# A change to a kernel

A Trainium2 kernel in raw Bass. Each change is traced through the code before it is run; then its result is given, and at the end why.

## The inputs

From the reference program:

~~~python
D_MODEL = 2048
BATCH = 1
SEQ = 256
DEPTH = 1
EPS = 1e-6
NSA_HEAD_DIM = 128
NSA_HEADS = D_MODEL // 256
NSA_KV_GROUPS = 2
NSA_HPG = NSA_HEADS // NSA_KV_GROUPS
NSA_WIDTH = NSA_HEADS * NSA_HEAD_DIM
NSA_KV_WIDTH = NSA_KV_GROUPS * NSA_HEAD_DIM
CMP_BLOCK = 32
CMP_STRIDE = 16
SLC_BLOCK = 64
SLC_TOPK = 16
WINDOW = 512
Q_BLOCK = 128
SEL_BIG = 1e6
RWKV_HEAD_DIM = 64
RWKV_HEADS = D_MODEL // 128
RWKV_WIDTH = RWKV_HEADS * RWKV_HEAD_DIM
W_RANK = 64
A_RANK = 64
G_RANK = 160
LNX_EPS = 64e-5
NSA_COLS = NSA_WIDTH + 6 * NSA_KV_WIDTH + 3 * NSA_HEADS
RWKV_COLS = 3 * RWKV_WIDTH + W_RANK + A_RANK + G_RANK
IN_COLS = NSA_COLS + RWKV_COLS
MIX_WIDTH = NSA_WIDTH + RWKV_WIDTH
MEM_TOKENS = 256
MEM_HEADS = 4
MEM_HEAD_DIM = D_MODEL // MEM_HEADS
N_GROUPS = 4
EXPERTS_PER_GROUP = 8
N_EXPERTS = N_GROUPS * EXPERTS_PER_GROUP
TOP_K_INNER = 2
EXPERT_FF = 256
kernel_name = "hymba_nsa_rwkv7_hiermoe_layer"
~~~

The reference program's inputs, by name, type and shape:

~~~text
x: float32 [1, 256, 2048]
mem: float32 [1, 256, 2048]
ln1_g: float32 [1, 2048]
w_in: float32 [1, 2048, 5944]
cmp_pos_k: float32 [1, 32, 128]
cmp_w1_k: float32 [1, 4096, 128]
cmp_w2_k: float32 [1, 128, 128]
cmp_pos_v: float32 [1, 32, 128]
cmp_w1_v: float32 [1, 4096, 128]
cmp_w2_v: float32 [1, 128, 128]
nsa_norm_g: float32 [1, 1024]
rwkv_mu: float32 [1, 3360]
rwkv_w0: float32 [1, 1024]
rwkv_w_up: float32 [1, 64, 1024]
rwkv_a0: float32 [1, 1024]
rwkv_a_up: float32 [1, 64, 1024]
rwkv_g_up: float32 [1, 160, 1024]
rwkv_k_k: float32 [1, 1024]
rwkv_k_a: float32 [1, 1024]
rwkv_r_k: float32 [1, 16, 64]
rwkv_lnx_g: float32 [1, 1024]
rwkv_lnx_b: float32 [1, 1024]
w_out: float32 [1, 2048, 2048]
ln_mem_g: float32 [1, 2048]
ln2_g: float32 [1, 2048]
wq_mem: float32 [1, 2048, 2048]
wk_mem: float32 [1, 2048, 2048]
wv_mem: float32 [1, 2048, 2048]
wo_mem: float32 [1, 2048, 2048]
ln3_g: float32 [1, 2048]
router_group_w: float32 [1, 2048, 4]
router_group_b: float32 [1, 4]
router_expert_w: float32 [1, 2048, 32]
router_expert_b: float32 [1, 32]
moe_w_gate: float32 [1, 32, 2048, 256]
moe_w_up: float32 [1, 32, 2048, 256]
moe_w_down: float32 [1, 32, 256, 2048]
lnf_g: float32 [2048]
~~~

## The kernel

This version passes the check below. Parts that the changes do not touch are left out, as marked.

~~~python
from contextlib import ExitStack
import concourse.bass as bass
from concourse import mybir
F32 = mybir.dt.float32
F32R = mybir.dt.float32r
I32 = mybir.dt.int32
ALU = mybir.AluOpType
ACT = mybir.ActivationFunctionType
AX = mybir.AxisListType
P = 128
T, D = 256, 2048
NT = T // P
NC = D // P
EPS = 1e-6
HD = 128
NH, NG = 8, 2
CMP, STRIDE = 32, 16
NCMP = (T - CMP) // STRIDE + 1
KAPPA = 0.6065306597126334
LNX_EPS = 64e-5
CH = 64
NCH = T // CH
CHUNKS = (slice(0, CH), slice(CH, 2 * CH))
NGRP = 4
NSA_COLS = 2584
RW = 1024
MH, MHD = 4, 512
NGR, EPG, NE, FF = 4, 8, 32, 256
CAP = P
UC = 256
RING = 4
MRAW = 3
SPLITS = 3
BIG = -1e30
class Progress:
    def __init__(self, sem, steps):
        self.sem, self.steps, self.n = sem, list(steps), 0
        self.value = {k: i + 1 for i, k in enumerate(self.steps)}
        assert len(self.value) == len(self.steps)
    def at(self, key):
        return self.sem, self.value[key]
    def mark(self, key):
        assert self.steps[self.n] == key, (self.steps[self.n], key)
        self.n += 1
        return self.sem, 1
def decoder_layer(nc, x_in, mem, ln1_g, w_in, cmp_pos_k, cmp_w1_k, cmp_w2_k, cmp_pos_v, cmp_w1_v,
# ... lines 47 to 51 left out
    with ctx:
        def sem(name):
            return ctx.enter_context(nc.semaphore(name))
        ARENA = 52992
        FIXED = 25280
        arenas = [ctx.enter_context(nc.sbuf_tensor("arena_fixed", [P, FIXED], F32)),
                  ctx.enter_context(nc.sbuf_tensor("arena_phases", [P, ARENA - FIXED], F32))]
        arena_base = nc.sbuf_base - 4 * ARENA
        def over(name, at, *dims, dtype=F32R):
            return nc.alloc_sbuf_tensor_at(name, [P, *dims], dtype, offset=arena_base + 4 * at)
        small_i = ctx.enter_context(nc.sbuf_tensor("small_i", [P, 128], I32))
        class Region:
            def __init__(self, start, end):
                self.at, self.end = start, end
# ... lines 66 to 79 left out
        UN = NC * UC
# ... lines 81 to 97 left out
        MEM_SLOT = 3
# ... lines 99 to 119 left out
        CR = r1.take(2, 2, 2, T)
        BK = r1.take(2, 2, T)
        BKt = r1.take(2, 2, 2, P)
        Vh = r1.take(2, 2, 2, P)
        AK = r1.take(2, 4, 2, P)
        AB = r1.take(2, 4, 2, P)
        XI = concatT[:, 0:4, :].rearrange("p (a b) (c d) -> p a (b c) d", a=2, c=2)
        XT = concatT[:, 4:8, :].rearrange("p (a b) (c d) -> p a (b c) d", a=2, c=2)
        AM = r1.take(2, 4, P)
        Ps = BK.rearrange("p a b (c d) -> p a (b c) d", c=2)
        S = r1.take(2, 2, CH)
# ... lines 131 to 163 left out
        HU = UN // 2
# ... lines 165 to 173 left out
        r5.at = -(-r5.at // 8) * 8
        def take_over(name, *dims):
            v = over(name, r5.at, *dims)
            r5.take(*dims)
            return v
# ... lines 179 to 182 left out
        G = take_over("gather_onehots", NT, P)
# ... lines 184 to 186 left out
        def raw_gu(j):
            return raw[:, j, :].rearrange("p (g c n) -> p g c n", g=2, n=FF)
        def raw_half(j, hf):
            if j == 2:
                return raw[:, j, hf * HU:hf * HU + HU]
            return raw_gu(j)[:, :, hf * (NC // 4):hf * (NC // 4) + NC // 4, :]
        def split_half(i, part, j):
            v = spl[i][:, part, :]
            return v if j == 2 else v.rearrange("p (c g n) -> p g c n", g=2, n=FF)
# ... lines 196 to 216 left out
        count_i = ctx.enter_context(nc.sbuf_tensor("visit_counts", [P, 4], I32))
        def slot(s):
            return ring[:, s, :]
        def unit_kc(s):
            return slot(s).rearrange("p (c n) -> p c n", n=UC)
# ... lines 222 to 224 left out
        def col(i):
            return prm[:, i:i + 1]
        bank = [ctx.enter_context(nc.psum_tensor(f"bank{i}", [P, 512], F32)) for i in range(8)]
        def b2(i, n=2):
            return bank[i][:, :].rearrange("p (a b) -> p a b", a=n)
        win = w_in[0].rearrange("(c p) n -> p c n", p=P)
        R0 = NSA_COLS
        units = []
        def wcols(w, c0):
            return w[:, :, c0:c0 + UC]
# ... lines 235 to 237 left out
        def rkv(g):
            for j in range(3):
                units.append((("rkv", g, j), win, R0 + j * RW + g * UC))
# ... lines 241 to 269 left out
        LOOPS = (("wout", w_out[0]), ("wq", wq_mem[0]), ("wo", wo_mem[0]))
        NLU = D // UC
        n_before = loop_first + NLU * len(LOOPS)
        assert index["mem"] % RING == MEM_SLOT
        NLT = NLU * len(LOOPS)
# ... lines 275 to 277 left out
        def full(u):
            return ring_full[u % RING], 16 * (u // RING + 1)
# ... lines 280 to 286 left out
        dve_self, act_self, pool_self = sem("dve_self"), sem("act_self"), sem("pool_self")
        class Chain:
            def __init__(self, eng, s):
                self.eng, self.s, self.n = eng, s, 0
            def __call__(self, ins):
                self.n += 1
                ins.then_inc(self.s, 1)
                self.eng.wait_ge(self.s, self.n)
# ... lines 295 to 297 left out
        TOKMAJOR = {("vs", 0), ("vw", 0)} | {("mv", i) for i in range(8)}
# ... lines 299 to 302 left out
        dve_c = Progress(sem("dve_params"), ["prm", "mixm", "gds"])
        act_c = Progress(sem("act_params"), ["tm"])
        LV = range(1, 6)
        pe_rw = Progress(sem("pe_rwkv"), [
            k for g in range(NGRP) for k in
            [("wa", g), ("ss", g), ("bon", g), ("tr", g), ("G", g, 0), ("G", g, 1)]
            + [k for lv in LV for k in [("P", g, lv, 0), ("P", g, lv, 1), ("X", g, lv, 0), ("X", g, lv, 1)]]
            + [k for c in range(NCH) for k in [("Z", g, c), ("U", g, c), ("Y", g, c)]]
            + [("mean", g), ("g", g)]])
        act_rw = Progress(sem("act_rwkv"), [
            k for g in range(NGRP) for k in
            [("th", g), ("exp", g), ("sq1", g), ("trb", g)]
            + [("Ps", g, lv, tt) for lv in LV for tt in range(2)]
            + [("Zs", g, c) for c in range(NCH)] + [("ys", g), ("sq2", g)]])
        dve_rw = Progress(sem("dve_rwkv"), [
            k for g in range(NGRP) for k in
            [("mix", g), ("kx2", g), ("D", g), ("ssm", g), ("bon", g), ("hat", g), ("Vh", g), ("G", g, 0),
             ("G", g, 1)]
            + [("X", g, lv, tt) for lv in LV for tt in range(2)]
            + [k for c in range(NCH) for k in
               ([("Us", g, c), ("S", g, c)] if c < NCH - 1 else [("Us", g, c)])]
            + [("yc", g), ("ve", g), ("out", g)]])
        pool_rw = Progress(sem("pool_rwkv"), [
            k for g in range(NGRP) for k in
            [("X0", g, 0), ("X0", g, 1)] + [("AM", g, lv, tt) for lv in LV for tt in range(2)]])
        NORMS = ("n1", "nm", "na", "n2", "n3")
        fills = {k: (4 if k == "na" else 8) for k in NORMS}
        act_n = Progress(sem("act_norm"), [k for n in NORMS + ("nf",) for k in [(n, "sq"), (n, "sqrt")]])
        dve_n = Progress(sem("dve_norm"), [k for n in NORMS for k in
                                           [(n, "var"), (n, "xn")] + [(n, "out", f) for f in range(fills[n])]]
                         + [("nf", "var"), ("nf", "out")])
        pe_n = Progress(sem("pe_norm"), [(n, f) for n in NORMS for f in range(fills[n])])
        HT = [(h, tt) for h in range(NH) for tt in range(NT)]
        NHT = len(HT)
        pe_a = Progress(sem("pe_nsa"), ["h", "kv"] + [
            k for i in range(NHT + 2) for k in
            ([("s", i)] if i < NHT else []) + ([("t", i - 1)] if 0 < i <= NHT else [])
            + ([("o", i - 2)] if i > 1 else [])])
        dve_a = Progress(sem("dve_nsa"), ["cube", "gelu", "kcmp"] + [
            k for i in range(NHT + 1) for k in
            ([("m", i)] if i < NHT else []) + ([("p", i - 1)] if i > 0 else [])])
        act_a = Progress(sem("act_nsa"), ["hc", "th"] + [
            k for i in range(NHT + 2) for k in
            ([("e", i)] if i < NHT else []) + ([("t", i - 1)] if 0 < i <= NHT else [])
            + ([("o", i - 2)] if i > 1 else [])])
        pool_a = Progress(sem("pool_nsa"), ["blk"])
        pe_loop = sem("pe_loop")
        loop_full = [sem(f"loop_raw_full{i}") for i in range(2)]
        loop_hi, loop_lo = sem("loop_hi"), sem("loop_lo")
# ... lines 352 to 364 left out
        BH = 6
        def half_unit(E, off):
            return off if E is None else BH * E + 4 + off
        def loads_of(E, off):
            return 1 if E is None else E + (2 if off < 4 else 1)
# ... lines 370 to 377 left out
        def freed(u):
            key = units[u][0]
            if key == "x":
                return pe_n.at(("n1", 7))
            if key == "mem":
                return pe_n.at(("nm", 7))
            if key in ("w1k", "w1v"):
                return pe_a.at("h")
            return pe_proj.at(u)
        FILLS = [26, 4, 4, 4, 3, 3] + [2] * 20 + [2] * 12 + [4]
        FILL2 = 11
        def bc(ap, *shape):
            return ap.broadcast_to([ap.shape[0], *shape])
        def flat(ap):
            return ap.rearrange("p a b -> p (a b)")
        block = ctx.enter_context(nc.Block())
        @block.sync
        def _(sp):
            def load(u):
                key, src, c0 = units[u]
                if key == "pad":
                    return
                if u >= RING and units[u - RING][0] != "pad":
                    sp.wait_ge(*freed(u - RING))
                s = u % RING
# ... lines 403 to 437 left out
            def load_up(g):
                if g:
                    sp.wait_ge(*pe_rw.at(("g", g - 1)))
                cs = slice(g * 256, g * 256 + 256)
                sp.dma_start(wup[0:64, :], rwkv_w_up[0, :, cs]).then_inc(s_up, 16)
                sp.dma_start(aup[0:64, :], rwkv_a_up[0, :, cs]).then_inc(s_up, 16)
                sp.dma_start(gup[:, 0, :], rwkv_g_up[0, 0:P, cs]).then_inc(s_up, 16)
                sp.dma_start(gup[0:32, 1, :], rwkv_g_up[0, P:, cs]).then_inc(s_up, 16)
# ... lines 446 to 469 left out
                def load_looped(i, s):
                    sp.wait_ge(loop_lo, 4 * i + 2 * (NLU * n + s - 1))
                    sp.dma_start(unit_kc(s), wv_[:, :, bass.ds((2 * i + s) * UC, UC)]).then_inc(loop_full[s], 16)
# ... lines 473 to 484 left out
            def moe_load(expert, j):
                if j < 2:
                    for gu, src in enumerate((moe_w_gate, moe_w_up)):
                        w = src[0, bass.ds(expert, 1)].rearrange("e (p c) n -> p (e c) n", p=P)
                        sp.dma_start(raw_gu(j)[:, gu], w[:, j * (NC // 2):j * (NC // 2) + NC // 2, :])\
                            .then_inc(moe_full[j], 16)
                else:
                    w = moe_w_down[0, bass.ds(expert, 1)]
                    sp.dma_start(raw[:, j, :].rearrange("p (c n) -> p c n", n=D),
                                 w.rearrange("e (c p) n -> p (e c) n", p=P)).then_inc(moe_full[j], 16)
            def moe_split(n):
                sp.wait_ge(dve_lo, n)
            def moe_body(E, gate_up, down):
                moe_split(BH * E)
                moe_load(gate_up, 0)
                moe_split(BH * E + 2)
                moe_load(gate_up, 1)
                moe_split(BH * E + 4)
                moe_load(down, 2)
# ... lines 504 to 528 left out
        def _(pe):
            def project(u, m):
# ... lines 531 to 542 left out
                if key in TOKMAJOR:
                    mm = pe.matmul(b[:, half * UC:half * UC + UC], hT[:, c, half * P:half * P + P], w[:, c, :],
                                   start=st, stop=en)
                elif key == "misc" and half == 0:
                    mm = pe.matmul(b[:, 0:T], w[:, c, 0:P], hT[:, c, :], start=st, stop=en)
                elif key == "misc":
                    mm = pe.matmul(b[0:64, T:2 * T], w[:, c, P:P + 64], hT[:, c, :], start=st, stop=en)
                elif key == "misc2" and half == 0:
                    mm = pe.matmul(b[0:32, 0:T], w[:, c, 32:64], hT[:, c, :], start=st, stop=en)
                elif key == "misc2":
# ... lines 553 to 566 left out
            def norm_transposes(name, src, nf):
                pe.wait_ge(*dve_n.at((name, "xn")))
                for f in range(nf):
                    tt, c4 = divmod(f, nf // 2)
                    if f >= 4:
                        pe.wait_ge(*dve_n.at((name, "out", f - 4)))
                    for j in range(4):
                        cc = 4 * c4 + j
                        mm = pe.transpose(bank[4 + f % 4][:, j * P:j * P + P], src[:, tt, cc * P:cc * P + P], ident)
                    mm.then_inc(*pe_n.mark((name, f)))
# ... lines 577 to 585 left out
            for g in range(NGRP):
                fl = fill_of[g]
                cur, at = [0], iter(FILLS)
                def gap(n=None):
                    n = next(at) if n is None else n
                    for _ in range(n):
                        if cur[0] < 32 * len(fl):
                            u, m = fl[cur[0] // 32], cur[0] % 32
                            project(u, m)
                            cur[0] += 1
# ... lines 596 to 603 left out
                for pi in range(2):
                    mm = pe.matmul(bank[3][:, pi * T:pi * T + T], aup[0:64, pi * P:pi * P + P], wad[0:64, 1, :],
                                   start=True, stop=True)
                mm.then_inc(*pe_rw.mark(("wa", g)))
                gap()
                pe.wait_ge(*dve_rw.at(("kx2", g)))
                pe.matmul(bank[4][:, :], bd64, tG.rearrange("p a b -> p (a b)"), start=True, stop=True)\
                  .then_inc(*pe_rw.mark(("ss", g)))
                gap()
                pe.wait_ge(*dve_rw.at(("bon", g)))
                pe.matmul(bank[5][:, :], bd64, tD.rearrange("p a b -> p (a b)"), start=True, stop=True)\
                  .then_inc(*pe_rw.mark(("bon", g)))
                gap()
                pe.wait_ge(*dve_rw.at(("hat", g)))
# ... lines 618 to 622 left out
                for tt in range(NT):
                    for pi in range(2):
                        mm = pe.transpose(bank[2][:, (2 * tt + pi) * P:(2 * tt + pi) * P + P],
                                          z[:, 4 + pi, tt * P:tt * P + P], ident)
                mm.then_inc(*pe_rw.mark(("tr", g)))
                gap()
                for tt in range(NT):
# ... lines 630 to 632 left out
                    else:
                        pe.wait_ge(*dve_rw.at(("G", g, 0)))
                    for j in range(2):
                        for h in range(4):
                            pi, q = divmod(h, 2)
                            mm = pe.matmul(b2(2 + 2 * (1 - j) + pi)[:, q, :].rearrange("p (a b) -> p a b", a=2),
                                           BK[:, j, pi, tt * P:tt * P + P], CR[:, pi, q, :, tt * P:tt * P + P],
                                           start=True, stop=True)
                    for h in range(4):
                        pi, q = divmod(h, 2)
                        mm = pe.matmul(bank[6][:, h * P:h * P + P], CR[:, pi, q, 0, tt * P:tt * P + P],
                                       BK[:, 0, pi, tt * P:tt * P + P], start=True, stop=True)
                    mm.then_inc(*pe_rw.mark(("G", g, tt)))
                    gap()
                for lv in LV:
                    for tt in range(NT):
                        pe.wait_ge(*pool_rw.at(("AM", g, lv, tt)))
                        if lv == 1:
                            pe.wait_ge(*pool_rw.at(("X0", g, tt)))
                            pe.wait_ge(*dve_rw.at(("G", g, 1)))
                        else:
                            pe.wait_ge(*dve_rw.at(("X", g, lv - 1, tt)))
                        for h in range(4):
                            for r in CHUNKS:
                                mm = pe.matmul(b2(2 + tt, 4)[r, h, r], AM[r, tt, h, r], XI[r, tt, h, r],
                                               start=True, stop=True)
                        mm.then_inc(*pe_rw.mark(("P", g, lv, tt)))
                        gap()
                    for tt in range(NT):
                        pe.wait_ge(*act_rw.at(("Ps", g, lv, tt)))
                        for h in range(4):
                            if lv < 5:
                                for r in CHUNKS:
                                    pe.matmul(b2(4 + tt, 4)[r, h, r], XT[r, tt, h, r], Ps[r, tt, h, r],
                                              start=True, stop=True)
                            for r in CHUNKS:
                                mm = pe.matmul(b2(6 + tt, 4)[r, h, r], Ps[r, tt, h, r], XT[r, tt, h, r],
                                               start=True, stop=True)
                        mm.then_inc(*pe_rw.mark(("X", g, lv, tt)))
                        gap()
                for c in range(NCH):
                    tt, half = divmod(c, 2)
                    Sc = S[:, c % 2]
                    pe.wait_ge(*(dve_rw.at(("S", g, c - 1)) if c else dve_rw.at(("X", g, 5, 1))))
                    for h in range(4):
                        pi, q = divmod(h, 2)
                        o = bank[2][:, h * CH:h * CH + CH]
                        if c:
                            pe.matmul(o, CR[:, pi, q, 0, tt * P:tt * P + P], Sc[:, pi, :], start=True, stop=False)
                        mm = pe.matmul(o, AK[:, tt, h, 0, :], Vh[:, half, tt, pi, q * CH:q * CH + CH],
                                       start=c == 0, stop=True)
                    mm.then_inc(*pe_rw.mark(("Z", g, c)))
                    gap()
                    pe.wait_ge(*act_rw.at(("Zs", g, c)))
                    for h in range(4):
                        mm = pe.matmul(bank[3][:, h * CH:h * CH + CH], XT[:, tt, h, :], Zs[:, h, :],
                                       start=True, stop=True)
                    mm.then_inc(*pe_rw.mark(("U", g, c)))
                    gap()
                    pe.wait_ge(*dve_rw.at(("Us", g, c)))
                    if c < NCH - 1:
# ... lines 694 to 699 left out
                    for h in range(4):
# ... lines 701 to 705 left out
                        mm = pe.matmul(o, Vh[:, half, tt, pi, q * CH:q * CH + CH],
                                       AK[:, tt, h, 1, half * CH:half * CH + CH], start=False, stop=True)
                    mm.then_inc(*pe_rw.mark(("Y", g, c)))
                    gap()
                pe.wait_ge(*act_rw.at(("ys", g)))
                pe.matmul(bank[6][:, :], bd64, tA.rearrange("p a b -> p (a b)"), start=True, stop=True)\
                  .then_inc(*pe_rw.mark(("mean", g)))
                gap()
                pe.wait_ge(*dve_rw.at(("yc", g)))
# ... lines 715 to 717 left out
                for pi in range(2):
                    pe.matmul(bank[3][:, pi * T:pi * T + T], gup[:, 0, pi * P:pi * P + P], gds[:, 0, :],
                              start=True, stop=False)
                    mm = pe.matmul(bank[3][:, pi * T:pi * T + T], gup[0:32, 1, pi * P:pi * P + P], gds[0:32, 1, :],
                                   start=False, stop=True)
                mm.then_inc(*pe_rw.mark(("g", g)))
                gap(32 * len(fl))
            pe.wait_ge(*pool_a.at("blk"))
# ... lines 726 to 743 left out
            def gap2(n):
                for _ in range(n):
                    if cur2[0] < 32 * len(mem_units):
                        u, m = mem_units[cur2[0] // 32], cur2[0] % 32
                        project(u, m)
                        cur2[0] += 1
# ... lines 750 to 765 left out
            def nsa_transposes(i):
                h, tt = HT[i]
                pe.wait_ge(*dve_a.at(("p", i)))
                if i:
                    pe.wait_ge(*act_a.at(("t", i - 1)))
                p_ = pr[:, i % 2]
                for j in range(2):
                    for kt in range(tt + 1):
                        pe.transpose(bank[5][:, (2 * j + kt) * P:(2 * j + kt) * P + P],
                                     p_[:, j * T + kt * P:j * T + kt * P + P], ident)
                pe.transpose(bank[6][0:NCMP, 0:P], p_[:, 2 * T:2 * T + NCMP], ident).then_inc(*pe_a.mark(("t", i)))
# ... lines 777 to 806 left out
            PASSES = ((0, 0), (0, 1), (1, 0))
# ... lines 808 to 895 left out
            def onehots(n, again):
                if again:
                    pe.wait_ge(dve_sc, 8 * n)
                for tt in range(NT):
                    mm = pe.transpose(bank[3][:, tt * P:tt * P + P], G[:, tt, :].bitcast(F32), ident)
                mm.then_inc(pe_gt, 1)
            def scatter(m):
                for f in range(8):
                    q, tt = divmod(f, 2)
                    if tt == 0:
                        pe.wait_ge(dve_os, 4 * m + q + 1)
                    if f >= 2:
                        pe.wait_ge(dve_sc, 8 * m + f - 1)
                    for part in range(2):
                        mm = pe.matmul(bank[3 - f % 2][:, :], Gt[:, tt, :], osp[q % 2][:, part, :],
                                       start=part == 0, stop=part == 1)
                    mm.then_inc(pe_sc, 1)
            def split_ready(E, off):
                n = half_unit(E, off)
                pe.wait_ge(dve_lo, n + 1)
            def gate_up(E, off, parity):
                split_ready(E, off)
                sl = spl[(off if E is None else 4 + off) % SPLITS]
                for c in range(NC // 4):
                    for k, (a, b) in enumerate(PASSES):
                        mm = pe.matmul(bank[parity][:, :], hs[a][:, NC // 4 * off + c, :],
                                       sl[:, b, c * 2 * FF:(c + 1) * 2 * FF], start=off + c + k == 0,
                                       stop=off == 3 and c == NC // 4 - 1 and k == 2)
                mm.then_inc(pe_hu, 1)
            def hidden_transposes(E):
                pe.wait_ge(dve_hid, E + 1)
                for j in range(2):
                    mm = pe.transpose(bank[2][:, j * P:j * P + P], hid[:, j * P:j * P + P], ident)
                mm.then_inc(pe_trh, 1)
            def down(E, start, stop, tail=False):
                pe.wait_ge(dve_tT, E + 1)
                for f in range(2):
                    off = f if tail else 4 + f
                    split_ready(E, off)
                    sl = spl[(4 + off) % SPLITS]
                    for q in range(4):
                        for k, (a, b) in enumerate(PASSES):
                            mm = pe.matmul(bank[4 + q][:, :], tTs[a][:, f, :], sl[:, b, q * 512:q * 512 + 512],
                                           start=start and f + k == 0, stop=stop and f + k == 3)
                    mm.then_inc(pe_hu, 1)
            def body(E, parity, start=False, stop=False):
                gate_up(E, 0, parity)
                gate_up(E, 1, parity)
                hidden_transposes(E)
                gate_up(E, 2, parity)
                gate_up(E, 3, parity)
                down(E, start, stop)
            def bodies(n):
                body(n * EPG, 1, start=True)
                with pe.Fori(0, EPG // 2 - 1) as j:
                    for k in range(2):
                        body(n * EPG + 2 * j + 1 + k, k)
            def group(n):
                gather(n, True)
                body(n * EPG - 1, 0, stop=True)
                scatter(n - 1)
                onehots(n, True)
                bodies(n)
# ... lines 959 to 976 left out
        def _(act):
            act_self_ = Chain(act, act_self)
            A = nc.scalar.activation
            def sumsq(name, src, n, junk):
                for tt in range(NT):
                    ins = A(junk, src[:, tt, 0:n], ACT.Square, accum_out=rms_s[:, tt:tt + 1])
                    if tt == 0:
                        act_self_(ins)
                ins.then_inc(*act_n.mark((name, "sq")))
                act.wait_ge(*dve_n.at((name, "var")))
                A(rms_s, rms_r, ACT.Sqrt).then_inc(*act_n.mark((name, "sqrt")))
            def copy_out(u):
# ... lines 989 to 999 left out
                elif key[0] == "rkv":
                    act.wait_ge(*(dve_rw.at(("mix", key[1] - 1)) if key[1] else dve_c.at("mixm")))
                    ins = nc.scalar.copy(zraw[:, 2 * key[2]:2 * key[2] + 2, 1:T + 1], b2(i))
                else:
                    j = key[1]
# ... lines 1005 to 1008 left out
                    else:
                        into, at = {"q": (qT, 2 * j), "mk": (kmT, 2 * j), "kc": (kvc, 0), "vc": (kvc, 2),
                                    "ks": (ksw, 0), "kw": (ksw, 2)}[key[0]]
                        dst = into[:, at:at + 2, :]
                    ins = nc.scalar.copy(dst, b2(i))
                ins.then_inc(*act_proj.mark(u))
            act.wait_ge(*full(0))
# ... lines 1016 to 1026 left out
            for g in range(NGRP):
                fl = fill_of[g]
                cur, at = [0], iter(FILLS)
                def gap(n=None):
                    n = next(at) if n is None else n
                    old, cur[0] = cur[0], min(cur[0] + n, 32 * len(fl))
                    for j in range(old // 32, cur[0] // 32):
                        copy_out(fl[j])
                act.wait_ge(*pe_rw.at(("wa", g)))
                for pi in range(2):
                    cw, ca = 2 * g + pi, 8 + 2 * g + pi
                    A(tA[:, pi, :], b2(2)[:, pi, :], ACT.Tanh, bias=prm2[:, cw:cw + 1], scale=0.5)
                    ins = A(tB[:, pi, :], b2(3)[:, pi, :], ACT.Tanh, bias=prm2[:, ca:ca + 1], scale=0.5)
                ins.then_inc(*act_rw.mark(("th", g)))
                gap()
                act.wait_ge(*dve_rw.at(("D", g)))
                A(flat(tE), flat(tD), ACT.Exp, scale=-KAPPA)
                A(flat(tH), flat(tD), ACT.Exp, scale=KAPPA)
                A(flat(tA), flat(tA), ACT.Exp, scale=-KAPPA)
                A(em, tC.rearrange("p a (c t) -> p a c t", t=CH)[:, :, :, CH // 2 - 1], ACT.Exp, scale=-KAPPA)\
                    .then_inc(*act_rw.mark(("exp", g)))
                act.wait_ge(*dve_rw.at(("ssm", g)))
                A(flat(tG), flat(tG), ACT.Sqrt).then_inc(*act_rw.mark(("sq1", g)))
                gap()
                gap()
                act.wait_ge(*pe_rw.at(("tr", g)))
                for tt in range(NT):
                    ins = nc.scalar.copy(BKt[:, tt].rearrange("p a b c -> p (a b c)"), bank[6 + tt][:, :])
                ins.then_inc(*act_rw.mark(("trb", g)))
                gap()
                gap()
                gap()
                for lv in LV:
                    for tt in range(NT):
                        act.wait_ge(*pe_rw.at(("P", g, lv, tt)))
                        for r in CHUNKS:
                            ins = nc.scalar.copy(Ps[r, tt, :, r], b2(2 + tt, 4)[r, :, r])
                        ins.then_inc(*act_rw.mark(("Ps", g, lv, tt)))
                        gap()
                    gap()
                    gap()
                for c in range(NCH):
                    act.wait_ge(*pe_rw.at(("Z", g, c)))
                    nc.scalar.copy(flat(Zs), bank[2][:, 0:T]).then_inc(*act_rw.mark(("Zs", g, c)))
                    gap()
                    gap()
                    if c < NCH - 1:
                        gap()
                act.wait_ge(*pe_rw.at(("Y", g, NCH - 1)))
                nc.scalar.copy(flat(tA), bank[5][:, :]).then_inc(*act_rw.mark(("ys", g)))
                gap()
                gap()
                act.wait_ge(*dve_rw.at(("ve", g)))
                A(flat(tG), flat(tG), ACT.Sqrt).then_inc(*act_rw.mark(("sq2", g)))
                gap(32 * len(fl))
            act.wait_ge(*dve_rw.at(("out", NGRP - 1)))
            act.wait_ge(*full(index["mem"]))
            sumsq("nm", mem_slot, D, flat(kmT)[:, 0:D])
            act.wait_ge(*pe_a.at("h"))
            for i in range(2):
# ... lines 1087 to 1092 left out
            def gap2(n):
                old, cur2[0] = cur2[0], min(cur2[0] + n, 32 * len(mem_units))
                for j in range(old // 32, cur2[0] // 32):
                    copy_out(mem_units[j])
            SC = HD ** -0.5
            for i in range(NHT + 2):
# ... lines 1099 to 1111 left out
                if 0 < i <= NHT:
# ... lines 1113 to 1117 left out
                    t_ = pT[:, (i - 1) % 2]
                    nc.scalar.copy(flat(t_[:, 0:4]).rearrange("p (a b) -> p a b", a=2)[:, :, 0:nk], b2(5)[:, :, 0:nk])
                    nc.scalar.copy(t_[0:NCMP, 4, :], bank[6][0:NCMP, 0:P]).then_inc(*act_a.mark(("t", i - 1)))
                    gap2(FILL2)
# ... lines 1122 to 1128 left out
            def activations_hi(dst, src, c0, c1):
                nc.scalar.copy(dst[:, c0:c1, :], src[:, c0:c1, :]).then_inc(src_hi, 1)
            def loop_weights(at, s):
                act.wait_ge(loop_full[s], 8 * at + 16)
                for h in range(2):
                    nc.scalar.copy(lspl[2 * s + h][:, 0, :], slot(s)[:, h * HU:h * HU + HU]).then_inc(loop_hi, 1)
            def loop_stream(n, out_copy=False, last=False):
                def step(i, s, weights):
                    act.wait_ge(pe_loop, 2 * i + n * NLU + s + 1)
                    if out_copy:
                        for half in range(2):
                            ins = nc.scalar.copy(qmT[:, bass.ds(4 * i + 2 * s + half, 1), :],
                                                 bank[2 * s + half][:, 0:UC].unsqueeze(1))
                        ins.then_inc(out_loop, 1)
                    if weights:
                        loop_weights(2 * i + n * NLU + 2, s)
# ... lines 1145 to 1162 left out
            for h in range(MH):
# ... lines 1164 to 1172 left out
                for j in range(2):
                    ins = nc.scalar.copy(over_concat[:, 4 * h + 2 * j:4 * h + 2 * j + 2, :], b2(5 + j))
                ins.then_inc(*act_m.mark(("o", h)))
            loop_stream(2, last=True)
# ... lines 1177 to 1184 left out
            def gathered(n):
                for f in range(4):
                    act.wait_ge(pe_hs, 4 * n + f + 1)
                    nc.scalar.copy(hs[0][:, 4 * f:4 * f + 4, :], b2(3 - f % 2, 4)).then_inc(act_hs, 1)
            def weights(E, off, tail=False):
                n = half_unit(E, off)
                j, hf = divmod(off + 4 * tail, 2)
                if hf == 0:
                    act.wait_ge(moe_full[j], (16 if j == 2 else 32) * loads_of(E, off + 4 * tail))
                if E is not None or off >= SPLITS:
                    act.wait_ge(pe_hu, n + 1 - SPLITS)
                i = (off if E is None else 4 + off) % SPLITS
                nc.scalar.copy(split_half(i, 0, j), raw_half(j, hf)).then_inc(act_hi, 1)
            def tanh(E, parity, done):
                act.wait_ge(pe_hu, done)
                A(thm, bank[parity][:, 0:FF], ACT.Tanh, scale=0.5).then_inc(act_th, 1)
            def hidden(E):
                act.wait_ge(pe_trh, E + 1)
                nc.scalar.copy(tTs[0][:, :, :], b2(2, 4)[:, 0:2, :]).then_inc(act_tT, 1)
            def down(m, q, done):
                if q < 2:
                    act.wait_ge(pe_hu, done)
                else:
                    act.wait_ge(pe_sc, 8 * m + 2 * q - 2)
                nc.scalar.copy(osp[q % 2][:, 0, :], bank[4 + q][:, :]).then_inc(act_os, 1)
            def body(E, parity, first=0):
                for off in range(first, 4):
                    weights(E, off)
                hidden(E)
                weights(E, 4)
                weights(E, 5)
                tanh(E + 1, parity, half_unit(E, 4))
            def bodies(n, first):
                body(n * EPG, 1, first)
                with act.Fori(0, EPG // 2 - 1) as j:
                    for k in range(2):
                        body(n * EPG + 2 * j + 1 + k, k)
# ... lines 1222 to 1255 left out
        def _(dve):
            link = Chain(dve, dve_self)
            V = nc.vector
# ... lines 1259 to 1273 left out
            def by_partition(ap):
                return ap.rearrange("q (p c) -> q c p", c=NC)
# ... lines 1276 to 1299 left out
            def shift_mix(dst, i, n, rows, mucol, tmp):
                link(V.tensor_tensor(tmp[0:rows, 0:n], zraw[0:rows, i:i + n, 0:T], zraw[0:rows, i:i + n, 1:T + 1],
                                     ALU.subtract))
                for j in range(n):
                    ins = V.scalar_tensor_tensor(out=dst[j], in0=tmp[0:rows, j, :], scalar=prm[0:rows, mucol + j:mucol + j + 1],
                                                 in1=zraw[0:rows, i + j, 1:T + 1], op0=ALU.mult, op1=ALU.add)
                return ins
# ... lines 1307 to 1316 left out
            for g in range(NGRP):
# ... lines 1318 to 1338 left out
                V.tensor_tensor(tA, tD, tA, ALU.subtract).then_inc(*dve_rw.mark(("D", g)))
                dve.wait_ge(*pe_rw.at(("ss", g)))
                V.tensor_scalar(flat(tG), bank[4][:, :], 1e-24, None, ALU.max).then_inc(*dve_rw.mark(("ssm", g)))
                dve.wait_ge(*act_rw.at(("sq1", g)))
# ... lines 1343 to 1361 left out
                V.tensor_tensor(fac[:, :, 0:NCH - 1], tE.rearrange("p a (c t) -> p a c t", t=CH)[:, :, 0:NCH - 1, CH - 1],
                                em[:, :, 1:NCH], ALU.mult).then_inc(*dve_rw.mark(("hat", g)))
                dve.wait_ge(*pe_rw.at(("bon", g)))
                V.tensor_tensor(tI, b2(5), zv, ALU.mult)
                dve.wait_ge(*pe_rw.at(("tr", g)))
                for half in range(2):
                    ins = V.tensor_scalar(Vh[:, half].rearrange("p a b c -> p (a b c)"), bank[2][:, :],
# ... lines 1369 to 1371 left out
                for tt in range(NT):
                    dve.wait_ge(*pe_rw.at(("G", g, tt)))
                    for pi in range(2):
                        for dst, b in ((AK, 2 + pi), (AB, 4 + pi)):
# ... lines 1376 to 1381 left out
                for lv in LV:
                    for tt in range(NT):
                        dve.wait_ge(*pe_rw.at(("X", g, lv, tt)))
                        if lv > 1:
                            dve.wait_ge(*dve_rw.at(("X", g, lv - 1, tt)))
                        else:
                            dve.wait_ge(*pool_rw.at(("X0", g, tt)))
                        for r in CHUNKS:
                            if lv < 5:
                                V.tensor_tensor(XI[r, tt, :, r], XI[r, tt, :, r], b2(4 + tt, 4)[r, :, r], ALU.add)
                            ins = V.tensor_tensor(XT[r, tt, :, r], XT[r, tt, :, r], b2(6 + tt, 4)[r, :, r], ALU.add)
                        ins.then_inc(*dve_rw.mark(("X", g, lv, tt)))
                for c in range(NCH):
                    dve.wait_ge(*pe_rw.at(("U", g, c)))
                    V.tensor_scalar(flat(Us), bank[3][:, 0:T], hm[:, c % 2:c % 2 + 1], None, ALU.mult)\
                        .then_inc(*dve_rw.mark(("Us", g, c)))
                    if c < NCH - 1:
                        dve.wait_ge(*pe_rw.at(("Y", g, c)))
                        Pc = bank[4][:, 0:2 * CH].rearrange("p (a b) -> p a b", a=2)
                        f_ = bc(fac[:, :, c:c + 1], 2, CH)
# ... lines 1402 to 1404 left out
                        V.tensor_tensor(S[:, (c + 1) % 2], S[:, c % 2] if c else Pc, f_, ALU.mult)\
                            .then_inc(*dve_rw.mark(("S", g, c)))
                dve.wait_ge(*pe_rw.at(("mean", g)))
                link(V.scalar_tensor_tensor(out=flat(tB), in0=bank[6][:, :], scalar=-1.0 / CH, in1=flat(tA),
                                            op0=ALU.mult, op1=ALU.add))
                V.tensor_tensor(tC, tB, tB, ALU.mult).then_inc(*dve_rw.mark(("yc", g)))
                dve.wait_ge(*pe_rw.at(("g", g)))
                V.tensor_scalar(flat(tG), bank[7][:, :], 1.0 / CH, LNX_EPS, ALU.mult, ALU.add)\
                    .then_inc(*dve_rw.mark(("ve", g)))
# ... lines 1414 to 1437 left out
            SC = HD ** -0.5
# ... lines 1439 to 1471 left out
            def activations_lo(dst, src, hi, o, count):
                dve.wait_ge(src_hi, count)
                V.tensor_tensor(dst[o], src[o], hi[o].bitcast(F32), ALU.subtract).then_inc(src_lo, 1)
            def loop_weights(at, s):
                for h in range(2):
                    dve.wait_ge(loop_hi, 2 * at + 2 * s + h + 1)
                    sl = lspl[2 * s + h]
                    V.tensor_tensor(sl[:, 1, :], slot(s)[:, h * HU:h * HU + HU],
                                    sl[:, 0, :].bitcast(F32), ALU.subtract).then_inc(loop_lo, 1)
# ... lines 1481 to 1488 left out
                def step(i, s, weights):
                    if residual:
                        dve.wait_ge(pe_loop, 2 * i + n * NLU + s + 1)
                        for tt in range(NT):
                            xs = x[:, tt, bass.ds((2 * i + s) * UC, UC)]
                            ins = V.tensor_tensor(xs, xs, bank[2 * s + tt][:, 0:UC], ALU.add)
                        ins.then_inc(out_loop, 1)
                    if weights:
                        loop_weights(2 * i + n * NLU + 2, s)
# ... lines 1498 to 1506 left out
            def split_n2(f):
                tt, c4 = divmod(f, 4)
                o = (everything, slice(4 * c4, 4 * c4 + 4), slice(tt * P, tt * P + P))
                activations_lo(over_hT, hT, over_concat, o, 3 + f)
            norm_out("n2", hT, c_ln2, then=split_n2)
            loop_stream(1, residual=False)
            def output_lo(h):
                dve.wait_ge(*act_m.at(("o", h)))
                for j in range(2):
                    o = (everything, slice(4 * h + 2 * j, 4 * h + 2 * j + 2), everything)
                    ins = V.tensor_tensor(over_hT[o], b2(5 + j), over_concat[o].bitcast(F32), ALU.subtract)
                ins.then_inc(src_lo, 1)
# ... lines 1519 to 1540 left out
            TT = V.tensor_tensor
            def first_only(dst, eq, w):
                n = w.shape[-1]
                link(TT(dst, eq, bc(w.unsqueeze(1), 2, n), ALU.mult))
                link(V.tensor_reduce(rtop, dst, AX.X, ALU.max))
                link(TT(dst, dst, bc(rtop.unsqueeze(2), 2, n), ALU.is_equal))
# ... lines 1547 to 1607 left out
            def weights(E, off, tail=False):
                j, hf = divmod(off + 4 * tail, 2)
                i = (off if E is None else 4 + off) % SPLITS
                dve.wait_ge(act_hi, half_unit(E, off) + 1)
                V.tensor_tensor(split_half(i, 1, j), raw_half(j, hf), split_half(i, 0, j).bitcast(F32), ALU.subtract)\
                    .then_inc(dve_lo, 1)
            def down(m, q):
                dve.wait_ge(act_os, 4 * m + q + 1)
                o = osp[q % 2]
                V.tensor_tensor(o[:, 1, :], bank[4 + q][:, :], o[:, 0, :].bitcast(F32), ALU.subtract).then_inc(dve_os, 1)
            def add(m, f):
                q, tt = divmod(f, 2)
                dve.wait_ge(pe_sc, 8 * m + f + 1)
                xs = x[:, tt, q * 512:q * 512 + 512]
                V.tensor_tensor(xs, xs, bank[3 - f % 2][:, :], ALU.add).then_inc(dve_sc, 1)
            def gathered(n):
                dve.wait_ge(pe_cm, n + 1)
                V.tensor_copy(wcol, bank[0][:, 0:EPG])
                for f in range(4):
                    dve.wait_ge(act_hs, 4 * n + f + 1)
                    o = slice(4 * f, 4 * f + 4)
                    V.tensor_tensor(hs[1][:, o, :], b2(3 - f % 2, 4), hs[0][:, o, :].bitcast(F32), ALU.subtract)\
                        .then_inc(dve_hs, 1)
            def onehots(n):
                dve.wait_ge(pe_gt, n + 1)
                V.tensor_copy(Gt[:, :, :], b2(3, 4)[:, 0:2, :]).then_inc(dve_gt, 1)
            def hidden_values(E, parity, e):
                dve.wait_ge(act_th, E + 1)
                V.tensor_copy(wc1, wcol[:, bass.ds(e, 1)])
                V.scalar_tensor_tensor(out=hid, in0=thm, scalar=1.0, in1=bank[parity][:, 0:FF], op0=ALU.add,
                                       op1=ALU.mult).then_inc(dve_h1, 1)
                dve.wait_ge(dve_h1, E + 1)
                V.scalar_tensor_tensor(out=hid, in0=hid, scalar=wc1, in1=bank[parity][:, FF:2 * FF], op0=ALU.mult,
                                       op1=ALU.mult).then_inc(dve_hid, 1)
            def hidden(E):
                dve.wait_ge(act_tT, E + 1)
                V.tensor_tensor(tTs[1][:, :, :], b2(2, 4)[:, 0:2, :], tTs[0][:, :, :].bitcast(F32), ALU.subtract)\
                    .then_inc(dve_tT, 1)
            def body(E, parity, e, first=0):
                for off in range(first, 4):
                    weights(E, off)
                hidden(E)
                weights(E, 4)
                weights(E, 5)
                hidden_values(E + 1, parity, e)
            def bodies(n, first):
                body(n * EPG, 1, 1, first)
                with dve.Fori(0, EPG // 2 - 1) as j:
                    for k in range(2):
                        body(n * EPG + 2 * j + 1 + k, k, 2 * j + 2 + k)
# ... lines 1658 to 1698 left out
        def _(pool):
            link = Chain(pool, pool_self)
            G_ = nc.gpsimd
            def select(ap, op, base, pattern, ch, fill=0.0):
                return G_.affine_select(out=ap, in_=ap, compare_op=op, fill=fill, base=base, pattern=pattern,
                                        channel_multiplier=ch)
# ... lines 1705 to 1718 left out
                link(G_.tensor_copy(M2[:, j, :], bd64))
                link(select(M2[:, j, :], ALU.is_gt if j == 0 else ALU.is_ge, 0, [[1, P]], -1))
            link(G_.tensor_copy(M0, bds[2]))
            link(select(M0, ALU.is_gt, 0, [[-1, P]], 1))
            link(G_.tensor_copy(MTk[:, 5, :], bd64))
            for k in range(5, 0, -1):
                link(G_.tensor_tensor(MTk[:, k, :], MTk[:, k, :], MTk[:, k - 1, :], ALU.subtract))
            for k in range(6):
                link(select(MTk[:, k, :], ALU.is_gt, 0, [[1, P]], -1))
            link(G_.memset(reset, 1.0))
            rv = reset.rearrange("p (c t) -> p c t", t=CH)
            link(select(rv, ALU.not_equal, 0, [[0, NCH], [1, CH]], 0))
            for j in range(2):
                v = hm[:, 2 * j:2 * j + 2]
                link(G_.memset(v, 1.0 - 2 * j))
                link(select(hm[:, 2 * j:2 * j + 1], ALU.is_ge, CH - 1, [[0, 1]], -1))
                link(select(hm[:, 2 * j + 1:2 * j + 2], ALU.is_ge, -CH, [[0, 1]], 1))
            for tt in range(NT):
                link(G_.memset(maskc[:, tt, :], 1.0))
                link(select(maskc[:, tt, :], ALU.is_ge, tt * P - CMP + 1, [[-STRIDE, 16]], 1))
                link(G_.memset(biasc[:, tt, :], 0.0))
                link(select(biasc[:, tt, :], ALU.is_ge, tt * P - CMP + 1, [[-STRIDE, 16]], 1, fill=BIG))
            G_.tensor_copy(maskc[:, 0, 15:16], maskc[:, 0, 15:16]).then_inc(*pool_c.mark("masks"))
            for g in range(NGRP):
                for tt in range(NT):
                    pool.wait_ge(*dve_rw.at(("G", g, tt)))
                    link(G_.tensor_tensor(XT[:, tt], AB[:, tt, :, 0, :], bc(MTk[:, 0, :].unsqueeze(1), 4, P), ALU.mult))
                    G_.tensor_tensor(XT[:, tt], XT[:, tt], bc(ident.unsqueeze(1), 4, P), ALU.add)\
                        .then_inc(*pool_rw.mark(("X0", g, tt)))
                for lv in LV:
                    for tt in range(NT):
                        if lv > 1:
                            pool.wait_ge(*pe_rw.at(("P", g, lv - 1, tt)))
                        G_.tensor_tensor(AM[:, tt], AB[:, tt, :, 0, :], bc(MTk[:, lv, :].unsqueeze(1), 4, P), ALU.mult)\
                            .then_inc(*pool_rw.mark(("AM", g, lv, tt)))
            pool.wait_ge(*dve_rw.at(("out", NGRP - 1)))
            pool.wait_ge(*act_proj.at(last_in))
            for i in range(2):
                for g in range(NG):
                    kv = kvc[:, 2 * i + g, :].rearrange("p (m r) -> p m r", r=STRIDE)
                    for lh in range(2):
                        o = blk[:, i, lh * 16:lh * 16 + 16, g * NCMP:g * NCMP + NCMP].rearrange("p l c -> p c l")
                        c0 = (c_posk, c_posv)[i] + lh * 16
                        ins = G_.tensor_tensor(o, kv[:, lh:lh + NCMP, :], bc(prm[:, c0:c0 + 16].unsqueeze(1), NCMP, 16),
                                               ALU.add)
            ins.then_inc(*pool_a.mark("blk"))
            for tt in range(NT):
                link(G_.memset(biasw[:, tt, :], 0.0))
                link(select(biasw[:, tt, :], ALU.is_ge, tt * P, [[-1, T]], 1, fill=BIG))
            G_.tensor_copy(biasw[:, 0, 0:1], biasw[:, 0, 0:1]).then_inc(*pool_c.mark("nsa"))
            pool.wait_ge(pe_loop, NLT)
            iota = G_.iota
            link(iota(ioti[:, 0:CAP], [[1, CAP]], base=0, channel_multiplier=0))
# ... lines 1772 to 1778 left out
            select(strictU, ALU.is_gt, 0, [[1, P]], -1).then_inc(*pool_c.mark("moe"))
            pool.wait_ge(*dve_r.at("posm"))
            def carry(k):
                G_.tensor_tensor(otick[:, k:k + 1], ones[:, 0:1], ones[:, 0:1], ALU.mult)
            def onehots(n):
                if n is None:
                    G_.tensor_copy(ccol, comb[:, :, 0:EPG])
                    G_.tensor_copy(pcol, posm[:, :, 0:1]).then_inc(pool_mc, 1)
                    pool.wait_ge(pool_mc, 1)
                else:
                    pool.wait_ge(pe_gt, n)
                    carry(0)
                    G_.tensor_copy(ccol, comb[:, :, bass.ds(n * EPG, EPG)])
                    G_.tensor_copy(pcol, posm[:, :, bass.ds(n, 1)]).then_inc(pool_mc, 1)
                    pool.wait_ge(pool_mc, n + 1)
                    carry(1)
                for tt in range(NT):
                    ins = G_.tensor_scalar(G[:, tt, :], iota_r, pcol[:, tt, :], None, ALU.is_equal)
                ins.then_inc(pool_g, 1)
            onehots(None)
            pool.wait_ge(*dve_r.at("ovi"))
            onehots(1)
            with pool.Fori(1, NGR) as n:
                onehots(n + 1)
_INS = ["x", "mem", "ln1_g", "w_in", "cmp_pos_k", "cmp_w1_k", "cmp_w2_k", "cmp_pos_v", "cmp_w1_v", "cmp_w2_v",
# ... lines 1804 to 1807 left out
_OUTS = [((1, T, D), "float32")]
def kernel(**inputs):
# ... lines 1810 to 1815 left out
    for name in _INS:
        a = _np.ascontiguousarray(inputs[name])
        arrays[f"in_{name}_dram"] = a
        args.append(nc.dram_tensor(f"in_{name}_dram", a.shape, _mybir.dt.from_np(a.dtype), kind="ExternalInput").ap())
    for i, (shape, dtype) in enumerate(_OUTS):
        dt = _mybir.dt.from_np(_np.dtype(dtype))
        args.append(nc.dram_tensor(f"out_{i}_dram", shape, dt, kind="ExternalOutput").ap())
# ... lines 1823 to 1827 left out
~~~

## The check

Each version is built for the chip and then run in the instruction-level simulator with its race detector on. The run must end, and the outputs must be finite and agree with the reference within bounds. A version can fail by a data race, a semaphore race, a deadlock, NaN or inf, wrong values, a read of memory that it has not written, or a refusal by the build. The simulator fills memory that was never written with NaN and refuses most reads of bytes that still belong to an earlier tile. The race detector takes semaphore waits and drains, with what follows from them, as order. Queue order serves between TensorE's matmuls and transposes, except in the row-tile case below; on another engine it does not order a compute instruction's write after an earlier compute instruction's read, whatever the distance. It also counts as data races, when nothing orders them, two engines on one PSUM bank and 32-partition quadrant, reads included; two matmuls from different row tiles of one tiling mode into one bank and quadrant; and two Pool instructions in which different Q7 cores both read or both write the same 16 partitions, the cores being counted from each operand's start partition. A wait on an engine's compute instruction covers its earlier compute instructions. Most reads of SBUF or PSUM bytes last written under another tensor's name are refused, padding included.

## Change 1, to the kernel above

~~~diff
--- before.py
+++ after.py
@@ -324,7 +324,7 @@
             + [("yc", g), ("ve", g), ("out", g)]])
         pool_rw = Progress(sem("pool_rwkv"), [
             k for g in range(NGRP) for k in
-            [("X0", g, 0), ("X0", g, 1)] + [("AM", g, lv, tt) for lv in LV for tt in range(2)]])
+            [("Ps0", g), ("X0", g, 0), ("X0", g, 1)] + [("AM", g, lv, tt) for lv in LV for tt in range(2)]])
         NORMS = ("n1", "nm", "na", "n2", "n3")
         fills = {k: (4 if k == "na" else 8) for k in NORMS}
         act_n = Progress(sem("act_norm"), [k for n in NORMS + ("nf",) for k in [(n, "sq"), (n, "sqrt")]])
@@ -654,7 +654,7 @@
                             pe.wait_ge(*dve_rw.at(("X", g, lv - 1, tt)))
                         for h in range(4):
                             for r in CHUNKS:
-                                mm = pe.matmul(b2(2 + tt, 4)[r, h, r], AM[r, tt, h, r], XI[r, tt, h, r],
+                                mm = pe.matmul(b2(2 + tt, 4)[r, h, r], AM[:, tt, h, r], XI[:, tt, h, r],
                                                start=True, stop=True)
                         mm.then_inc(*pe_rw.mark(("P", g, lv, tt)))
                         gap()
@@ -663,10 +663,10 @@
                         for h in range(4):
                             if lv < 5:
                                 for r in CHUNKS:
-                                    pe.matmul(b2(4 + tt, 4)[r, h, r], XT[r, tt, h, r], Ps[r, tt, h, r],
+                                    pe.matmul(b2(4 + tt, 4)[r, h, r], XT[:, tt, h, r], Ps[:, tt, h, r],
                                               start=True, stop=True)
                             for r in CHUNKS:
-                                mm = pe.matmul(b2(6 + tt, 4)[r, h, r], Ps[r, tt, h, r], XT[r, tt, h, r],
+                                mm = pe.matmul(b2(6 + tt, 4)[r, h, r], Ps[:, tt, h, r], XT[:, tt, h, r],
                                                start=True, stop=True)
                         mm.then_inc(*pe_rw.mark(("X", g, lv, tt)))
                         gap()
@@ -1059,6 +1059,8 @@
                 for lv in LV:
                     for tt in range(NT):
                         act.wait_ge(*pe_rw.at(("P", g, lv, tt)))
+                        if lv == 1 and tt == 0:
+                            act.wait_ge(*pool_rw.at(("Ps0", g)))
                         for r in CHUNKS:
                             ins = nc.scalar.copy(Ps[r, tt, :, r], b2(2 + tt, 4)[r, :, r])
                         ins.then_inc(*act_rw.mark(("Ps", g, lv, tt)))
@@ -1740,6 +1742,11 @@
                 link(select(biasc[:, tt, :], ALU.is_ge, tt * P - CMP + 1, [[-STRIDE, 16]], 1, fill=BIG))
             G_.tensor_copy(maskc[:, 0, 15:16], maskc[:, 0, 15:16]).then_inc(*pool_c.mark("masks"))
             for g in range(NGRP):
+                pool.wait_ge(*pe_rw.at(("G", g, 1)))
+                Ps_ = Ps.rearrange("p a b c -> p (a b) c")
+                link(G_.memset(Ps_[CHUNKS[0], :, CHUNKS[1]], 0.0))
+                G_.memset(Ps_[CHUNKS[1], :, CHUNKS[0]], 0.0).then_inc(*pool_rw.mark(("Ps0", g)))
+                pool.wait_ge(*pool_rw.at(("Ps0", g)))
                 for tt in range(NT):
                     pool.wait_ge(*dve_rw.at(("G", g, tt)))
                     link(G_.tensor_tensor(XT[:, tt], AB[:, tt, :, 0, :], bc(MTk[:, 0, :].unsqueeze(1), 4, P), ALU.mult))
~~~

### Trace

1. The diff, hunk by hunk.
   - `pool_rw` gains a step `("Ps0", g)` at the head of each group, so 12 steps per group become 13.
   - The P matmul reads `AM[:, tt, h, r]` and `XI[:, tt, h, r]`: contraction goes from 64 to 128 partitions. Output stays in bank 2 + tt.
   - The two X matmuls read `XT[:, ...]` and `Ps[:, ...]` over 128 partitions. Outputs stay in banks 4 + tt and 6 + tt.
   - ACT waits on `Ps0` before its first `Ps` copy in a group.
   - Pool waits on `pe_rw` `("G", g, 1)`, zeroes the off-diagonal halves of `Ps` with two memsets, and waits for the second.

2. Semaphore counts. Each group has 1 + 2 + 10 = 13 marks. `Ps0` of g = 0 is value 1, `X0` 2 and 3, `AM` 4 to 13; `Ps0` of g = 1 is 14; `Ps0` of g = 3 is 40. The Pool code marks `Ps0`, then X0 for tt 0 and 1, then AM by lv and tt, so the assertion in `mark` holds. PE and DVE waits go through `at`, which recomputes values. Could value 14 be met by a different increment? Only Pool increments it. The 13 before it precede the linked first memset, and that link's wait covers earlier Pool instructions. The `Ps0` increment is therefore the only possible fourteenth.

3. Shapes of the memsets. `BK` is (2, 2, 256); `Ps` views it as [128, 2, 4, 128]. `Ps_` merges 2 and 4: strides 512 and 128 merge to 8 steps of 128. The first memset covers partitions 0–63, columns 64–127 of the 8 blocks; the second covers partitions 64–127, columns 0–63. ACT's copies write `Ps[r, tt, :, r]`, the two diagonal quarters. Together every byte of `Ps` is written. All are views of `BK`, under one tensor name. A memset is a normal SBUF write for Pool. Whether the builder objects to the region's dtype lies in the unseen `take`; the verdict does not rest on it.

4. Does the zeroing destroy `BK` while something reads it? PE reads `BK` in the G matmuls: `BK[:, j, pi, ...]` moving, and `BK[:, 0, pi, ...]` as moving operand into bank 6. The increment of `("G", g, 1)` is on the last of those, and MATMULs complete in program order, so Pool's wait covers all of them and the earlier transposes of group g. DVE wrote `BK` before `("hat", g)`, which PE waited on. PE's G for tt = 1 also waited on `dve_rw` `("G", g, 0)`, so DVE work through that point is covered. What remains on DVE is the tt = 1 evacuation from banks into `AK`, `AB` and their companions; part of it is left out, but its printed operands are banks 2 to 5 with `AK` and `AB`. No printed conflict.

5. Group g + 1: DVE rewrites `BK` after finishing group g. DVE's X waits reach PE X, which waited on ACT `Ps`, which now waited on `Ps0`. The memsets of g precede the rewrite. The memsets of g + 1 come after PE's G of g + 1, later than every PE read of `Ps` in g.

6. Pool cores. Counted from the start partition, the second memset has cores 0–3 on partitions 64–127, where a 128-partition instruction has cores 4–7. Does it collide with Pool neighbours? Before it: for g = 0 the unlinked `maskc` copy, for g ≥ 1 the unlinked `AM` of lv 5, tt 1. The first memset is linked, and its wait covers those; it itself starts at partition 0 with matching cores. After it: `pool.wait_ge(*pool_rw.at(("Ps0", g)))` stands before the first `XT` product. Both sides are ordered. The Trainium skill's GPSIMD reference demands just such a semaphore wait where cores differ, since consecutive Pool instructions are no barrier.

7. Deadlock. Pool at g waits for PE `G(g, 1)`. PE needs `dve_rw` `("G", g, 0)` for it, and DVE reaches that after PE `G(g, 0)`. Pool's first product in g needs that same DVE event, so it cannot itself require Pool's group-g work. At g = 1, PE reaches G(1, 1) after finishing g = 0, whose AM marks Pool has issued by then: Pool's last AM for g = 0 waits on P(0, 4, 1) only. ACT's wait on `Ps0` needs only that chain. No cycle. The lines 630–632 are left out, but they stood before G in the original too and can name only steps PE already depended on.

8. Does PE read `Ps` after the zeros? PE waits on `act_rw` `("Ps", g, 1, 0)`; ACT waited on `Ps0` before that copy. For tt = 1 and for lv 2 to 5 the order follows. ACT never writes the off-diagonal quarters, so zeros stay for all five levels.

9. Values of the P product. For r = 0 the extra rows 64–127 contribute AM[64:, 0:64] times XI[64:, 0:64]. `AM` is `AB` times `MTk[:, lv]`. `MTk[:, 5]` starts as a copy of `bd64` and the lower ones as smaller blocks, then come differences of them and a triangular select: zero off the 64-blocks. `AB` comes from banks 4 and 5, filled by full 128-partition G matmuls, hence finite. The factor is zero if `XI` is finite there.

10. Is `XI` written off the diagonal? Its first write is among lines 1376–1381, left out. Bank 6 receives full [128, 128] products per head, and `M0` is built over 128 columns from `bds[2]`, which indicates a full-width masked write. Nothing printed restricts it to quarters; later updates touch only `[r, tt, :, r]`. This is an input not settled by printed code.

11. Values of the X products. `XT` is fully written by Pool as `AB` times `MTk[:, 0]` plus `ident`, and its off-diagonal was already consumed by U through `XT[:, tt, h, :]`. DVE updates only diagonal quarters. With `Ps` and `XT` both block diagonal the extra terms are 0 × 0. Sums equal the former 64-row ones.

12. Order of the wider reads. `XT` for lv = 1: PE waits on `X0` of tt in P. For lv > 1: PE waits on DVE `X(lv-1, tt)`. DVE's next write to `XT` or `XI` follows PE `X(lv, tt)`. `XI` for lv = 1 follows `("G", g, 1)` on DVE. Pool's overwrite of `AM` waits on P of the previous level. All accesses are ordered.

13. PE legality and PSUM. The operands start at partition 0 with 128 rows, 64 stationary columns and N = 64; outputs start at partition 0 or 64, allowed column positions. Each matmul is its own start/stop group, so `first_mm` clearing loses no sum. The two r halves now share one row tile and write different quadrants, which removes a row-tile pairing.

14. Weighing. No fault follows from the printed lines. The riskiest new access is the second memset, with its shifted Pool cores and the aliased `BK` bytes; it is closed by the `link` before it, the `Ps0` wait after it and the `G(g, 1)` wait ahead. Residual doubt is the unseen `XI` write and the region's dtype. The forecast is that the version passes.

Verdict before the run: it passes the check (chance of passing: 87 in 100).

### Result

The version passed the check. It also gave the right result on a Trainium2 chip.

## Why change 1 passed

A near version failed with a data race:

~~~text
RaceCondition: Serialization hazard (Pool instruction with Q7 core 0 writing SBUF partitions 64-79 then Pool instruction with Q7 core 4 writing SBUF partitions 64-79): the earlier instruction is Pool instruction #65 and engine Pool is only synchronized with Pool instructions through #63 when the current instruction issues; two Q7 cores both reading, or both writing, the same 16 SBUF partitions at the same time can corrupt data and hang the Pool engine (seen on trn2 hardware). Make the Pool engine wait for the earlier instruction's completion before it issues the current one.
Earlier instruction:
[cut]
~~~

From that version to this one:

~~~diff
--- before.py
+++ after.py
@@ -1744,7 +1744,8 @@
             for g in range(NGRP):
                 pool.wait_ge(*pe_rw.at(("G", g, 1)))
-                for r, other in (CHUNKS, CHUNKS[::-1]):
-                    ins = G_.memset(Ps[r, :, :, other].rearrange("p a b c -> p (a b) c"), 0.0)
-                ins.then_inc(*pool_rw.mark(("Ps0", g)))
+                Ps_ = Ps.rearrange("p a b c -> p (a b) c")
+                link(G_.memset(Ps_[CHUNKS[0], :, CHUNKS[1]], 0.0))
+                G_.memset(Ps_[CHUNKS[1], :, CHUNKS[0]], 0.0).then_inc(*pool_rw.mark(("Ps0", g)))
+                pool.wait_ge(*pool_rw.at(("Ps0", g)))
                 for tt in range(NT):
                     pool.wait_ge(*dve_rw.at(("G", g, tt)))
~~~

The easiest place to break is the pair of memsets on Pool. `Ps_[CHUNKS[1], :, CHUNKS[0]]` starts at partition 64, so Q7 cores 0-3 write partitions 64-127. The next Pool instruction, the product into `XT[:, tt]`, starts at partition 0, so its cores 4-7 write those same partitions.

The rule, stated in the check and the message, is that two Pool instructions in which different cores both write the same 16 partitions need a completion wait between them. The Trainium skill's GPSIMD reference adds that consecutive Pool instructions do not synchronise the cores.

The line that keeps this right is `pool.wait_ge(*pool_rw.at(("Ps0", g)))`. In the near version `ins.then_inc` marked the second memset, but Pool never waited for it. The message puts core 0 on partitions 64-79 in #65, then core 4, with Pool synchronized only through #63. #65 is likely the second memset and the later one the first `XT` product; the message as cut does not name them. `link` on the first memset does not separate that pair. The `Ps0` wait does, and it also covers the first memset.

The zeros themselves follow PE's `("G", g, 1)`, after which no printed line reads `BK` in that group. ACT's wait on `Ps0` puts them before PE reads `Ps` over 128 rows.

The trace in hindsight. The forecast was right. Step 6 decided it: it found cores 0-3 against cores 4-7 on partitions 64-127 and closed the pair with the `Ps0` wait, which is exactly what the near version lacked.

Step 4 has one false statement: "`BK[:, j, pi, ...]` moving". In those G matmuls `BK` is the first input after the output, hence the stationary operand; it is moving only in the matmul into bank 6. The order argument is unaffected. Step 6 also overstates the skill page, which asks for the wait where a Pool instruction reads partitions that a different core wrote; for this pair, which writes `Ps` and then `XT`, the rule is the check's.

Step 10 rested on left-out lines for the off-diagonal writes of `XI`, step 3 left the dtype open, and step 7 assumed what lines 630–632 hold. The pass settles that the build accepts the memsets and that the wider `XI` reads give correct values.

To carry over. When a Pool instruction is added on an operand that starts at a partition other than 0, count its Q7 cores from that start and check for a completion wait between it and each Pool neighbour that reaches the same partitions with other cores. An increment on the added instruction is not enough unless a wait or an explicit drain on Pool also covers that instruction.
